# A change to a kernel

A Trainium2 kernel in raw Bass. Each change is traced through the code before it is run; then its result is given, and at the end why.

## The inputs

From the reference program:

~~~python
D_MODEL = 1024
BATCH = 1
SEQ = 512
DEPTH = 1
DEC_BATCH = 1
DEC_SEQ = 1024
PAST_LEN = 128
N_MEM = 256
GRID_W = 64
HEAD_DIM = 64
D_MIX = D_MODEL
D_SGU = D_MIX // 2
SGU_HEADS = D_SGU // HEAD_DIM
D_NA = D_MIX - D_SGU
NA_HEADS = D_NA // HEAD_DIM
D_IN = 2 * D_SGU + 3 * D_NA
CHUNK = 128
NA_KH_MAX = 8
NA_KW = 16
NA_QCOLS = 16
NA_KCOLS = 2 * NA_KW
N_COL_BLOCKS = GRID_W // NA_QCOLS
XA_HEADS = 4
XA_HEAD_DIM = 128
D_XA = XA_HEADS * XA_HEAD_DIM
N_GROUPS = 4
EXPERTS_PER_GROUP = 8
N_EXPERTS = N_GROUPS * EXPERTS_PER_GROUP
TOP_K_IN_GROUP = 2
D_EXPERT = 128
EPS = 1e-6
kernel_name = 'hymba_gmlp_natten_hmoe_encoder'
_drawn_inputs = setup_inputs
def setup_inputs(seed: int = 0) -> dict:
    key = jax.random.key(seed)
    ks = jax.random.split(key, 32)
    nrm = lambda k, shape, s: jax.random.normal(k, shape, jnp.float32) * s
    gain = lambda k, shape: 1.0 + 0.02 * jax.random.normal(k, shape, jnp.float32)
    L = DEPTH
    return {
        'x_prompt': nrm(ks[0], (BATCH, SEQ, D_MODEL), 1.0),
        'x_sample': nrm(ks[1], (DEC_BATCH, DEC_SEQ, D_MODEL), 1.0),
        'mem_prompt': nrm(ks[2], (BATCH, N_MEM, D_MODEL), 1.0),
        'mem_sample': nrm(ks[3], (DEC_BATCH, N_MEM, D_MODEL), 1.0),
        'g_mix': gain(ks[4], (L, D_MODEL)),
        'w_in': nrm(ks[5], (L, D_MODEL, D_IN), D_MODEL ** -0.5),
        'g_sgu_v': gain(ks[6], (L, D_SGU)),
        'sgu_w': nrm(ks[7], (L, SGU_HEADS, CHUNK, CHUNK), CHUNK ** -0.5),
        'sgu_b': 1.0 + nrm(ks[8], (L, SGU_HEADS, CHUNK), 0.02),
        'na_rpb': nrm(ks[9], (L, NA_HEADS, 2 * NA_KH_MAX - 1, 2 * NA_KW - 1), 0.1),
        'g_out_a': gain(ks[10], (L, D_SGU)),
        'g_out_b': gain(ks[11], (L, D_NA)),
        'w_out': nrm(ks[12], (L, D_MIX, D_MODEL), D_MIX ** -0.5),
        'g_xattn': gain(ks[13], (L, D_MODEL)),
        'g_mem': gain(ks[14], (L, D_MODEL)),
        'w_xq': nrm(ks[15], (L, D_MODEL, D_XA), D_MODEL ** -0.5),
        'w_xkv': nrm(ks[16], (L, D_MODEL, 2 * D_XA), D_MODEL ** -0.5),
        'w_xo': nrm(ks[17], (L, D_XA, D_MODEL), D_XA ** -0.5),
        'g_moe': gain(ks[18], (L, D_MODEL)),
        'w_router_group': nrm(ks[19], (L, D_MODEL, N_GROUPS), D_MODEL ** -0.5),
        'w_router_expert': nrm(ks[20], (L, D_MODEL, N_EXPERTS), D_MODEL ** -0.5),
        'w_exp_gate': nrm(ks[21], (L, N_EXPERTS, D_MODEL, D_EXPERT), D_MODEL ** -0.5),
        'w_exp_up': nrm(ks[22], (L, N_EXPERTS, D_MODEL, D_EXPERT), D_MODEL ** -0.5),
        'w_exp_down': nrm(ks[23], (L, N_EXPERTS, D_EXPERT, D_MODEL), D_EXPERT ** -0.5),
        'g_final': gain(ks[24], (D_MODEL,)),
    }
def setup_inputs(seed=0):
    import zlib
    import numpy as np
    out = dict(_drawn_inputs(seed))
    spreads = {}
    factors = {'g_sgu_v': 3.302,
     'sgu_b': 3.382,
     'g_out_a': 2.897,
     'g_out_b': 2.825,
     'g_xattn': 8.0,
     'g_mem': 5.429,
     'g_final': 8.114,
     'g_moe': 8.0}
    for name, (base, spread) in spreads.items():
        noise = np.random.default_rng([zlib.crc32(name.encode()), seed]).standard_normal(out[name].shape)
        drawn = base * np.exp(spread * noise) if base else spread * noise
        out[name] = __import__('jax').numpy.asarray(drawn.astype(out[name].dtype))
    for name, factor in factors.items():
        out[name] = (out[name] * factor).astype(out[name].dtype)
    return out
~~~

## The kernel

This version passes the check below. Parts that the changes do not touch are left out, as marked.

~~~python
import concourse.bass as bass
from concourse import mybir
from contextlib import ExitStack
F32 = mybir.dt.float32
F32R = mybir.dt.float32r
I32 = mybir.dt.int32
ALU = mybir.AluOpType
ACT = mybir.ActivationFunctionType
AX = mybir.AxisListType.X
P = 128
D = 1024
KT = D // P
SEQ_P, SEQ_S = 512, 1024
T = SEQ_P + SEQ_S
NT = T // P
# ... lines 16 to 18 left out
HALF = 512
NH = 8
HD = 64
# ... lines 22 to 30 left out
NG, EPG = 4, 8
NE = NG * EPG
FE = 128
# ... lines 34 to 40 left out
NOVER = (2 * T + NE * (P - 1)) // P - NE
NOVER += 4 - NOVER % 4
NBLK = NE + NOVER
TG = 4
RING = 6
W_RING = 10
OVER_SLOTS = (2, 6, 8, 9, 0, 1)
AHEAD = 6
def hymba_encoder(nc, a, y_prompt, y_sample):
    ctx = ExitStack()
    with ctx:
        def sem(name):
            return ctx.enter_context(nc.semaphore(name))
        def pair(name):
            return [sem(f"{name}_{j}") for j in range(2)]
        used = [0]
        def at(kb, *shape, dt=F32):
            used[0] += 1
            base = nc.sbuf_base + (-nc.sbuf_base) % 32
            return nc.alloc_sbuf_tensor_at(f"at_{kb}_{used[0]}".replace(".", "_"), [P, *shape], dt, offset=base + int(kb * 1024))[:]
        bank = [ctx.enter_context(nc.psum_tensor(f"bank{i}", [P, 512], F32)) for i in range(8)]
        def dram(name, shape, dt=F32):
            return nc.dram_tensor(name, shape, dt, kind="Internal").ap()
        y_mix = dram("y_mix", [T, 2 * HALF])
# ... lines 65 to 72 stand in the diff
        g_mix, g_xattn, g_mem, g_out = (small[:, 8 * n:8 * n + 8] for n in range(4))
        sgu_b = small[:, 40:48]
        neg_half = small[:, 48:49]
        eps = small[:, 49:50]
        ms = small[:, 64:96]
        ms_eps = small[:, 96:128]
        rs = small[:, 128:160]
# ... lines 80 to 112 left out
        H = at(0, NT, D)
# ... lines 114 to 142 left out
        q_x = [at(kb, XH, CH) for kb in (152, 160, 194)]
# ... lines 144 to 146 left out
        gm_row = at(188, D)
        r_T = [at(144 + 4 * j, KT, P) for j in range(2)]
# ... lines 149 to 166 stand in the diff
        gates = [at(187.75 + 0.0625 * n, NT) for n in range(4)]
        r11 = at(168, NE, NT - 1)
        r23 = at(170, NOVER, NE)
        over_one, over_at_one = at(168, NT, NE), at(169.5, NT, NE)
        over_e_sums = [at(173 + 0.125 * n, NE) for n in range(4)]
# ... lines 172 to 185 stand in the diff
        iota_blk = at(187.5, NBLK)
        slots_kb = [48, 60, 108, 0, 12, 24, 84, 36, 72, 96]
        w_gu = [at(kb, 2, KT, FE) for kb in slots_kb]
        w_gu_lo = [at(kb, 2, KT, FE, dt=F32R) for kb in slots_kb]
        w_dn = [at(kb + 8, D) for kb in slots_kb]
        w_gu_hi = [at(kb, 2, KT, FE, dt=F32R) for kb in (194, 160)]
        x_g = [at(120 + 4 * j, D) for j in range(RING)]
# ... lines 193 to 195 left out
        y_st = [at(176 + 4 * j, D) for j in range(2)]
# ... lines 197 to 203 stand in the diff
        g_mix_here = sem("g_mix_here")
        xT_stored, xT_here = pair("xT_stored"), [sem(f"xT_here_{n}") for n in range(NCH)]
        consts_here = sem("consts_here")
        sgu_w_gv_here = sem("sgu_w_gv_here")
        x_here = pair("x_here")
        w_qk_here = w_in_here[1]
        bias_here = sem("bias_here")
        vals_here = pair("vals_here")
# ... lines 212 to 218 stand in the diff
        g_sgu_t, sgu_evac = sem("g_sgu_t"), sem("sgu_evac")
        v_done, u_done, v_gelu, u_gelu, v_sq, v_rs, vn_ready, mix_done, mix_bias, ya_mul, ya_sq, vya_eps, ya_rs, yan_ready = (
            sem(n) for n in ("v_done", "u_done", "v_gelu", "u_gelu", "v_sq", "v_rs", "vn_ready", "mix_done",
                             "mix_bias", "ya_mul", "ya_sq", "vya_eps", "ya_rs", "yan_ready"))
        att_done, att_copied = sem("att_done"), sem("att_copied")
        chunk2_done, qk_done, qk_evac_v, qk_evac_s = sem("chunk2_done"), pair("qk_done"), pair("qk_evac_v"), pair("qk_evac_s")
        hi_made, lo_made = sem("hi_made"), sem("lo_made")
        diag_ready, s_done, s_biased, p_exp, s_rcp = (
            sem(n) for n in ("diag_ready", "s_done", "s_biased", "p_exp", "s_rcp"))
        pt_done, pt_evac_s, pt_evac_v, o_done, o_evac = (
            sem(n) for n in ("pt_done", "pt_evac_s", "pt_evac_v", "o_done", "o_evac"))
        w_out_here, w_kv_xo_here, w_xq_rt_here = (sem(n) for n in ("w_out_here", "w_kv_xo_here", "w_xq_rt_here"))
        rows_here, xr_here = pair("rows_here"), pair("xr_here")
        yb_ready, yt_done = pair("yb_ready"), pair("yt_done")
        yT_evac, wo_done, h_added = sem("yT_evac"), sem("wo_done"), pair("h_added")
        mem_here = sem("mem_here")
        n_sq, n_eps, n_rs, n_ready, nt_done, nt_evac = (sem(n) for n in ("n_sq", "n_eps", "n_rs", "n_ready", "nt_done", "nt_evac"))
        xn_stored = [sem(f"xn_stored_{n}") for n in range(4)]
        h_moved = sem("h_moved")
        mm_done, mm_evac = sem("mm_done"), sem("mm_evac")
        sx_done, sx_max, sx_neg, px_exp, sx_rcp, px_ready, ptx_done, ptx_evac = (
            sem(n) for n in ("sx_done", "sx_max", "sx_neg", "px_exp", "sx_rcp", "px_ready", "ptx_done", "ptx_evac"))
        route, route_exp, exp_done, chosen, count_done, slot_ready = (
            sem(n) for n in ("route", "route_exp", "exp_done", "chosen", "count_done", "slot_ready"))
        slots_done, table_ready = (
            sem(n) for n in ("slots_done", "table_ready"))
        w_e_here = [sem(f"w_e_here_{n}") for n in range(W_RING)]
        xg_here = [sem(f"xg_here_{n}") for n in range(RING)]
        xgt_done, xg_hi, xg_lo, gu_done, e_silu, e_act, act_turned, act_evac, y_done, y_evac_s, y_evac_v = (
# ... lines 248 to 257 stand in the diff
        stages = []
# ... lines 259 to 273 left out
            return calls + [(mm, "route", tiles[-1])]
# ... lines 275 to 451 left out
        def tiles(eng, body, pairs=NT // 2):
# ... lines 453 to 468 left out
        def _(sp):
# ... lines 470 to 618 left out
            sp.dma_start(w_rt[:, :, 0:NG], a["w_router_group"][0].rearrange("(k p) n -> p k n", p=P)).then_inc(w_xq_rt_here, 16)
            sp.dma_start(w_rt[:, :, NG:], a["w_router_expert"][0].rearrange("(k p) n -> p k n", p=P)).then_inc(w_xq_rt_here, 16)
            def load_gate_up(e, n):
                one = slice(e, e + 1) if isinstance(e, int) else bass.ds(e, 1)
                sp.dma_start(w_gu[n][:, 0], a["w_exp_gate"][0, one].rearrange("e (p k) f -> p (e k) f", p=P)).then_inc(w_e_here[n], 16)
                sp.dma_start(w_gu[n][:, 1], a["w_exp_up"][0, one].rearrange("e (p k) f -> p (e k) f", p=P)).then_inc(w_e_here[n], 16)
            def load_down(e, n):
                one = slice(e, e + 1) if isinstance(e, int) else bass.ds(e, 1)
                sp.dma_start(w_dn[n], a["w_exp_down"][0, one].rearrange("e p d -> (e p) d")).then_inc(w_e_here[n], 16)
# ... lines 628 to 633 left out
            sp.wait_ge(mm_done, n_groups["q", NCH - 1, XH - 1] + 1)
# ... lines 635 to 641 stand in the diff
            for t in range(2 * TPC):
# ... lines 643 to 646 left out
            sp.wait_ge(h_moved, 16 * 2 * TPC)
# ... lines 648 to 652 left out
            sp.wait_ge(h_moved, 16 * 9)
# ... lines 654 to 659 left out
            sp.wait_ge(h_moved, 16 * NT)
# ... lines 661 to 667 left out
            for e in range(W_RING, NE):
                sp.wait_ge(gu_done, e - W_RING + 1)
# ... lines 670 to 676 stand in the diff
                sp.wait_ge(y_done, b - RING + 1)
# ... lines 678 to 705 stand in the diff
        @blk.gpsimd
        def _(pool):
# ... lines 708 to 714 left out
            def rsqrt(col, squares, n_sq, eps_sem, n_eps, out_sem):
                pool.wait_ge(squares, n_sq)
                pool.tensor_tensor(ms_eps[:, col:col + 1], ms[:, col:col + 1], eps, ALU.add).then_inc(eps_sem, 1)
                pool.wait_ge(eps_sem, n_eps)
                pool.tensor_tensor(rs[:, col:col + 1], ms_eps[:, col:col + 1], neg_half, ALU.pow).then_inc(out_sem, 1)
# ... lines 720 to 771 left out
            def rsqrt_pair(i, j):
                n = i + 1 + NT // 2
                rsqrt(j, x_sq[j], n, x_eps, NT + 2 * i + j + 1, x_rs[j])
            pool.wait_ge(diag_ready, 2 * NPAIR * NKG)
            tiles(pool, lambda i, j, last: rsqrt_pair(i, j))
            def routing_constants():
# ... lines 778 to 784 stand in the diff
                pool.memset(before, 1.0).then_inc(pool_made, 1)
                pool.memset(ones, 1.0).then_inc(pool_made, 1)
                pool.memset(so_far[:, 0], 0.0).then_inc(pool_made, 1)
                pool.wait_ge(pool_made, MADE_ROUTE - 1)
# ... lines 789 to 798 left out
            pool.wait_ge(pool_made, MADE_ROUTE + RING)
            pool.wait_ge(table_ready, 1)
            for j in range(4):
                pool.wait_ge(xn_stored[j], 16 * NT // 4)
            def gather(b):
                pool.indirect_dma_start(out=x_g[b % RING], out_offset=None, in_=xn_moe,
                                        in_offset=bass.IndirectOffsetOnAxis(ap=slot_src[:, b:b + 1], axis=0),
                                        bounds_check=T - 1, oob_is_err=False).then_inc(xg_here[b % RING], 16)
# ... lines 807 to 821 stand in the diff
            for b in range(NE, NBLK):
                with pool.If(used > b - NE):
                    if b + RING < NBLK:
                        pool.wait_ge(xgt_done, 2 * (b + 1))
                        gather(b + RING)
# ... lines 827 to 833 stand in the diff
                first = isinstance(i, int) and i == 0
                if first:
                    act.wait_ge(rows_here[j], 16)
# ... lines 837 to 842 left out
                nc.scalar.activation(x_junk0 if first else x_junk, x_in[j], ACT.Square,
                                     scale=D ** -0.5, accum_out=ms[:, j:j + 1]).then_inc(x_sq[j], 1)
# ... lines 845 to 876 left out
            def tile_work(i, j, last):
# ... lines 878 to 890 left out
                nc.scalar.activation(sq_junk, v_g, ACT.Square, scale=HALF ** -0.5,
                                     accum_out=ms[:, 2:3]).then_inc(v_sq, 1)
# ... lines 893 to 905 left out
                nc.scalar.activation(sq_junk, y_a, ACT.Square, scale=HALF ** -0.5,
                                     accum_out=ms[:, 3:4]).then_inc(ya_sq, 1)
# ... lines 908 to 925 left out
            def head_pair(hp):
                base = NSTEP * hp
                def exps(s):
                    width = len(NA_GROUPS[s // 2][0]) * P
                    for n in range(2):
                        act.wait_ge(s_biased, 2 * (base + s) + n + 1)
                        p = na_p[s % 2][:, n, 0:width]
                        nc.scalar.activation(p, p, ACT.Exp, bias=na_st[:, 2 * (s % 2) + n:2 * (s % 2) + n + 1], scale=-1.0,
                                             accum_out=na_st[:, 4 + 2 * (s % 2) + n:5 + 2 * (s % 2) + n]).then_inc(p_exp, 1)
# ... lines 935 to 950 left out
            def square_y(i, j):
                act.wait_ge(rows_here[j], 16 * (i + 2))
                act.wait_ge(x_sq[1 - j], NT // 2 + i + j)
                nc.scalar.activation(yb_junk, y_cat[j][:, HALF:], ACT.Square, scale=HALF ** -0.5,
                                     accum_out=ms[:, j:j + 1]).then_inc(x_sq[j], 1)
# ... lines 956 to 999 left out
            for what, n in order:
                if what == "sq":
# ... lines 1002 to 1011 left out
                    nc.scalar.activation(norm_rows(n), H[:, t], ACT.Square, scale=D ** -0.5,
                                         accum_out=ms[:, norm_col(n):norm_col(n) + 1]).then_inc(n_sq, 1)
# ... lines 1014 to 1039 left out
                elif what == "S":
# ... lines 1041 to 1043 left out
                    for h in range(2):
                        k = 2 * (n % 4) + h
                        nc.scalar.activation(p_x[n % 4][:, h], bank[6 + n % 2][:, h * N_MEM:(h + 1) * N_MEM], ACT.Exp,
                                             bias=xa_st[:, 8 + k:9 + k], scale=XA_SCALE,
                                             accum_out=xa_st[:, 16 + k:17 + k]).then_inc(px_exp, 1)
# ... lines 1049 to 1079 left out
            def evac_y(b, j, half):
                act.wait_ge(y_done, b + 1)
                act.wait_ge(y_sent[j], 16 * half)
                nc.scalar.activation(y_st[j][:, 0:HALF], bank[5][:], ACT.Copy).then_inc(y_evac_s, 1)
# ... lines 1084 to 1096 left out
            def overflow(b, j, n, i, half):
                silu(b, j)
# ... lines 1099 to 1111 stand in the diff
            nc.vector.memset(bias_src, MASKED).then_inc(fill_made, 1)
            def scale_x(i, j):
                dve.wait_ge(x_rs[j], i + 1)
                nc.vector.tensor_scalar(x_in[j], x_in[j], rs[:, j:j + 1], None, ALU.mult).then_inc(xs_ready[j], 1)
            def evac_xT(i, j):
# ... lines 1117 to 1121 left out
                for n in range(2):
                    g = g_mix[:, 4 * n:4 * n + 4].unsqueeze(2).to_broadcast([P, 4, P])
                    nc.vector.tensor_tensor(x_T[j][:, 4 * n:4 * n + 4], bank[n][:].rearrange("p (k t) -> p k t", k=4), g,
                                            ALU.mult).then_inc(xf_evac, 1)
# ... lines 1126 to 1265 left out
            def add_rows(i, j, last, last_pair):
# ... lines 1267 to 1287 left out
                for n in range(2):
                    cols = slice(n * HALF, (n + 1) * HALF)
# ... lines 1290 to 1296 left out
            def step(ins):
                done[0] += 1
                ins.then_inc(route, 1)
                dve.wait_ge(route, done[0])
            def over_tokens(v, n):
                return v.unsqueeze(2).to_broadcast([P, v.shape[1], n])
# ... lines 1303 to 1309 left out
            g_one, g_tmp = rs8[0][:, :, 0:NG], rs8[1][:, :, 0:NG]
            e_sel, e_sel2, e_tmp, one1, one2 = rs8[2:7]
            by_group = "p t (g e) -> p t g e"
            def choose(g, part):
                tiles = slice(TG * g, TG * (g + 1))
# ... lines 1315 to 1327 left out
                elif part == 2:
                    step(nc.vector.scalar_tensor_tensor(e_sel2, one1, -3.0e38, e_sel, ALU.mult, ALU.add))
                    step(nc.vector.tensor_reduce(e_max2, e_sel2, AX, ALU.max))
                    first_max(one2, e_sel2, e_max2, first_e, e_tmp, e_best2)
                    diff = nc.vector.tensor_tensor(logit[:, tiles, NG], e_max2, e_max, ALU.subtract)
                    if g == 2:
# ... lines 1334 to 1342 stand in the diff
                            step(added)
                    added.then_inc(chosen, 1)
                    dve.wait_ge(chosen, g + 1)
            def place_tokens(g):
# ... lines 1347 to 1364 stand in the diff
                    lo(n)
# ... lines 1366 to 1373 left out
                elif what == "pre":
                    dve.wait_ge(n_rs, n + 1)
# ... lines 1376 to 1394 left out
                elif what == "mm":
# ... lines 1396 to 1398 left out
                    if kind == "xo":
                        t, half = which
                        cols = slice(half * HALF, (half + 1) * HALF)
# ... lines 1402 to 1416 left out
                elif what == "S":
# ... lines 1418 to 1423 left out
                    nc.vector.tensor_scalar(xa_st[:, 8 + k:10 + k], xa_st[:, k:k + 2], -XA_SCALE, None, ALU.mult).then_inc(sx_neg, 1)
                elif what == "px":
# ... lines 1426 to 1428 left out
                    dve.wait_ge(sx_rcp, n + 1)
# ... lines 1430 to 1438 stand in the diff
                e_exp = logit[:, :, NG]
                g_sum, g_top, e_sum, e_rcp = gates
                dve.wait_ge(exp_done, 1)
                step(nc.vector.tensor_reduce(g_sum, logit[:, :, 0:NG], AX, ALU.add))
                step(nc.vector.reciprocal(g_top, g_sum))
                step(nc.vector.tensor_scalar(e_sum, e_exp, 1.0, None, ALU.add))
# ... lines 1445 to 1450 stand in the diff
                                             iota_j.unsqueeze(1).to_broadcast([P, NE, NT - 1]), ALU.is_gt))
                step(nc.vector.tensor_reduce(n_over, r11, AX, ALU.add))
                step(nc.vector.tensor_tensor_scan(over_incl, ones[:, 0:NE], n_over, 0.0, ALU.mult, ALU.add))
                step(nc.vector.tensor_tensor(over_at, over_incl, n_over, ALU.subtract))
# ... lines 1455 to 1466 left out
            def overflow_first_block(k):
                step(nc.vector.tensor_tensor(over_one, over_tokens(first_of[:, k], NE), iota_e.unsqueeze(1).to_broadcast([P, NT, NE]), ALU.is_equal))
                step(nc.vector.tensor_tensor(over_at_one, over_one, over_at.unsqueeze(1).to_broadcast([P, NT, NE]), ALU.mult))
                step(nc.vector.tensor_reduce(at_f[:, k], over_at_one, AX, ALU.add))
            def overflow_index():
                step(nc.vector.scalar_tensor_tensor(index_f, at_f, float(P), block_f, ALU.mult, ALU.add))
                step(nc.vector.tensor_tensor(index_f, index_f, is_over, ALU.mult))
                step(nc.vector.tensor_scalar(index_f, index_f, float(-P), None, ALU.add))
# ... lines 1475 to 1494 stand in the diff
                elif b == 2:
                    overflow_places()
                elif b in (3, 4):
# ... lines 1498 to 1506 left out
            def split_xg(b):
                for h in range(2):
                    dve.wait_ge(xg_hi, 2 * b + h + 1)
                    nc.vector.tensor_tensor(x_gT_lo[b % 2][:, 4 * h:4 * h + 4], bank[h][:].rearrange("p (k t) -> p k t", k=4),
                                            x_gT_hi[b % 2][:, 4 * h:4 * h + 4].bitcast(F32), ALU.subtract).then_inc(xg_lo, 1)
# ... lines 1512 to 1514 left out
                nc.vector.tensor_copy(x_gT[j][:, 4:8], bank[1][:].rearrange("p (k t) -> p k t", k=4)).then_inc(xg_lo, 2)
# ... lines 1516 to 1531 stand in the diff
                    split_xg(b + 1)
# ... lines 1533 to 1541 left out
            evac_y(NE - 1, (NE - 1) % 2, (NE - 1) // 2)
            def overflow(b, j, n, i, half):
# ... lines 1544 to 1566 stand in the diff
            def transpose_x(i, j):
                pe.wait_ge(xs_ready[j], i + 1)
# ... lines 1569 to 1672 left out
            def head_pair(hp):
                base = NSTEP * hp
                def scores(s):
# ... lines 1676 to 1680 left out
                    for n in range(2):
                        block = 2 * (s % 2) + n
# ... lines 1683 to 1750 left out
            for what, n in stages:
# ... lines 1752 to 1762 left out
                elif what == "count":
                    if n == 0:
                        pe.wait_ge(pool_made, MADE_ROUTE)
                        pe.wait_ge(px_exp, 2 * 8 * NCH)
                    pe.wait_ge(chosen, n + 1)
                    pe.wait_ge(slot_ready, 3 * n)
                    rank = bank[6][:, 0:TG * NE]
                    nc.tensor.matmul(rank, before, chosen_e[:, TG * n:TG * (n + 1)].rearrange("p t e -> p (t e)"), start=True, stop=False)
                    nc.tensor.matmul(rank, ones, so_far[:, TG * n:TG * (n + 1)].rearrange("p t e -> p (t e)"),
                                     start=False, stop=True).then_inc(count_done, 1)
                elif what == "slots":
# ... lines 1774 to 1780 stand in the diff
                    kind, *which = groups[n]
# ... lines 1782 to 1786 left out
                    if kind == "k_mem":
                        h, seq = which
                        pe.wait_ge(lo_made, max(lo_at["w_xk", h], lo_at["mem", 2 * seq + 1]) + 1)
                        cols = slice(h * P, (h + 1) * P)
# ... lines 1791 to 1799 left out
                    elif kind == "q":
                        c, h = which
                        pe.wait_ge(lo_made, max(lo_at["w_xq", h], lo_at["h", TPC * c + TPC - 1, 1]) + 1)
                        cols = slice(h * P, (h + 1) * P)
# ... lines 1804 to 1811 left out
                    elif kind == "xo":
# ... lines 1813 to 1815 left out
                        rows, cols = slice(t % TPC * P, (t % TPC + 1) * P), slice(half * HALF, (half + 1) * HALF)
# ... lines 1817 to 1826 left out
                        mm = nc.tensor.matmul(b if kind == "route" else b[:], w, x, start=(k == 0), stop=(k == len(steps) - 1))
# ... lines 1828 to 1839 left out
                elif what == "PT":
# ... lines 1841 to 1843 left out
                    for h in range(2):
                        for m in range(2):
                            last = nc.tensor.transpose(bank[2 + n % 2][:, (2 * h + m) * P:(2 * h + m + 1) * P],
# ... lines 1847 to 1856 stand in the diff
                pe.wait_ge(xg_here[n], 16 * (r + 1))
                pe.wait_ge(xg_hi, 2 * b)
# ... lines 1859 to 1863 left out
            def gate_up(b):
# ... lines 1865 to 1867 left out
                if b >= 2:
                    pe.wait_ge(e_act, b - 1)
# ... lines 1870 to 1885 left out
            def down(b, j, slot):
# ... lines 1887 to 1891 left out
                mm.then_inc(y_done, 1)
# ... lines 1893 to 1902 left out
            def overflow(b, j, n, i, half):
                slot, n_loads = over_weights(n, i)
                gate_up_whole(b, j, slot, n_loads)
# ... lines 1906 to 1912 stand in the diff
          "g_out_a", "g_out_b", "w_out", "g_xattn", "g_mem", "w_xq", "w_xkv", "w_xo", "g_moe", "w_router_group",
# ... lines 1914 to 1928 left out
~~~

## The check

Each version is built for the chip and then run in the instruction-level simulator with its race detector on. The run must end, and the outputs must be finite and agree with the reference within bounds. A version can fail by a data race, a semaphore race, a deadlock, NaN or inf, wrong values, a read of memory that it has not written, or a refusal by the build. The simulator fills memory that was never written with NaN and refuses most reads of bytes that still belong to an earlier tile.

## Change 1, to the kernel above

~~~diff
--- before.py
+++ after.py
@@ -65,8 +65,7 @@
         v_att = dram("v_att", [T, HALF])
         rpb_pad = dram("rpb_pad", [NH * 15, 96])
         xn_moe = dram("xn_moe", [T, D])
-        y_tok = dram("y_tok", [2 * T, D])
-        h_kept = dram("h_kept", [T, D])
+        h_sum = dram("h_sum", [T, D])
         xT_hi_all, xT_lo_all = dram("xT_hi_all", [P, KT, T]), dram("xT_lo_all", [P, KT, T])
         ident = at(192, P)
         small = at(192.5, 224)
@@ -149,18 +148,18 @@
         w_rt = at(202, KT, NG + NE)
         logit = at(203.25, NT, NG + NE)
         gate = at(205, 2, NT)
+        gate_slot = at(206.5, NBLK)
         rank_of, first_of = at(205.25, 2, NT), at(205.375, 2, NT)
         slot_src = at(205.5, NBLK, dt=I32)
-        slot_dst = at(206.5, NBLK, dt=I32)
-        second = at(206.75, NBLK)
         over_e = at(205.75, NOVER, dt=I32)
         over_n = at(206.25, 1, dt=I32)
         chosen_e = at(152, NT, NE)
         so_far = at(153.5, NT + 1, NE)
-        one = [at(kb, 2, TG, NE) for kb in (155.25, 164.25)]
+        one = [at(kb, 2, TG, NE) for kb in (155.25, 164.25, 165.25)]
         sel = at(156.25, TG, NE)
         one_rank = at(156.75, 2, TG, NE)
-        in_place = [at(158 + 2 * k, TG, P, dt=F32R) for k in range(2)]
+        in_place = [[at(kb + 2 * k, TG, P, dt=F32R) for k in range(2)] for kb in (158, 176, 180)]
+        in_gate = [at(kb, 2, TG, NE) for kb in (166.25, 162, 170)]
         in_block = at(162, 2, TG, NE, dt=F32R)
         rs8 = [at(163 + 0.125 * n, TG, EPG) for n in range(8)]
         rs1 = [at(164 + 0.03125 * n, TG) for n in range(8)]
@@ -172,14 +171,14 @@
         over_f = at(173.5, NOVER)
         rank_i, place_i = (at(kb, 2, NT, dt=I32) for kb in (174, 174.125))
         over_small = [at(174.25 + 0.125 * n, 2, NT) for n in range(5)]
-        over_place = [at(188 + 2 * n, TG, P, dt=F32R) for n in range(2)]
-        over_block = [at(175 + 0.5 * n, TG, NOVER, dt=F32R) for n in range(2)]
+        over_place = [at(188 + 2 * n, TG, P) for n in range(2)]
+        over_block = [at(171 + n, TG, 2, NOVER) for n in range(2)]
         iota_e = at(193.375, NE)
         iota_b = at(193.5, NOVER)
         iota_j = at(193.625, NT - 1)
         first_g = at(193.6875, NG)
         first_e = at(193.75, EPG)
-        token = at(193.8125, 2, 2 * NT)[:, :, 0:NT]
+        token = at(193.8125, NT)
         before = at(184.25, P)
         ones = at(184.75, P)
         iota_p = at(187, P)
@@ -197,7 +196,7 @@
         silu_g = [at(184 + 0.5 * j, FE) for j in range(2)]
         e_out = [at(185 + 0.5 * j, FE) for j in range(2)]
         act_T = [at(186 + 0.5 * j, P) for j in range(2)]
-        y_g = [[at(48 + 8 * t + 4 * n, D) for n in range(2)] for t in range(NT)]
+        out_rows, out_junk = ([at(48 + 8 * t + 4 * n, D) for t in range(NT)] for n in range(2))
         gf_row = at(188, D)
         blk = ctx.enter_context(nc.Block())
         w_in_here = [pair(f"w_in_here_{n}") for n in range(3)]
@@ -212,7 +211,7 @@
         v_stored, ya_stored = pair("v_stored"), pair("ya_stored")
         na_stored = pair("na_stored")
         pool_made, fill_made = (sem(n) for n in ("pool_made", "fill_made"))
-        MADE_CONST, MADE_BIAS, MADE_ZERO, MADE_ROUTE = 4, 6, 8, 21
+        MADE_CONST, MADE_BIAS, MADE_ZERO, MADE_ROUTE = 4, 6, 8, 20
         x_sq, x_rs, xs_ready, xt_done = (pair(n) for n in ("x_sq", "x_rs", "xs_ready", "xt_done"))
         x_eps = sem("x_eps")
         xf_evac = sem("xf_evac")
@@ -248,10 +247,10 @@
             sem(n) for n in ("xgt_done", "xg_hi", "xg_lo", "gu_done", "e_silu", "e_act", "act_turned", "act_evac",
                              "y_done", "y_evac_s", "y_evac_v"))
         y_sent = pair("y_sent")
-        f_add, f_out = sem("f_add"), sem("f_out")
-        yg_here, out_sent = [*rows_here, *(sem(f"yg_here_{n}") for n in range(2, AHEAD))], sem("out_sent")
-        def yg_count(t):
-            return (16 + 16 * NT // 2 if t % AHEAD < 2 else 0) + 32 * (t // AHEAD + 1)
+        f_out = sem("f_out")
+        sum_here, out_sent = [*rows_here, *(sem(f"sum_here_{n}") for n in range(2, AHEAD))], sem("out_sent")
+        def sum_count(t):
+            return (16 + 16 * NT // 2 if t % AHEAD < 2 else 0) + 16 * (t // AHEAD + 1)
         TPC = CH // P
         norms = [("mem", n) for n in range(4)] + [("h", t) for t in range(NT)] + [("moe", t) for t in range(NT)]
         groups = []
@@ -635,7 +634,7 @@
             sp.dma_start(gm_row, a["g_moe"][0].partition_broadcast(P)).then_inc(consts_here, 16)
             def keep_rows(t):
                 sp.wait_ge(mm_evac, n_groups["xo", t, 1] + 1)
-                sp.dma_start(h_kept[t * P:(t + 1) * P], H[:, t]).then_inc(h_moved, 16)
+                sp.dma_start(h_sum[t * P:(t + 1) * P], H[:, t]).then_inc(h_moved, 16)
             def load_expert(e):
                 load_gate_up(e, e % W_RING)
                 load_down(e, e % W_RING)
@@ -670,7 +669,7 @@
                 load_gate_up(e, e % W_RING)
                 sp.wait_ge(y_done, e - W_RING + 1)
                 load_down(e, e % W_RING)
-            sp.wait_ge(table_ready, 4)
+            sp.wait_ge(table_ready, 2)
             def load_overflow(b, j, n, i, half):
                 slot, _ = over_weights(n, i)
                 e = sp.value_load(over_e[0:1, bass.ds(b - NE, 1)], min_val=0, max_val=NE - 1)
@@ -678,28 +677,24 @@
                 load_gate_up(e, slot)
                 load_down(e, slot)
             overflow_blocks(sp, load_overflow)
-            sp.wait_ge(y_done, 28)
-            for t in range(NT):
-                sp.dma_start(H[:, t], h_kept[t * P:(t + 1) * P]).then_inc(h_moved, 16)
             sp.dma_start(gf_row, a["g_final"].partition_broadcast(P)).then_inc(consts_here, 16)
             used = sp.value_load(over_n[0:1, 0:1], min_val=0, max_val=NOVER)
             sp.wait_ge(y_sent[0], 16 * (NE // 2) + 16 * ((used + 1) // 2))
             sp.wait_ge(y_sent[1], 16 * (NE // 2) + 16 * (used // 2))
-            def load_y(t):
-                for k in range(2):
-                    sp.dma_start(y_g[t][k], y_tok[k * T + t * P:k * T + (t + 1) * P]).then_inc(yg_here[t % AHEAD], 16)
+            def load_sum(t):
+                sp.dma_start(H[:, t], h_sum[t * P:(t + 1) * P]).then_inc(sum_here[t % AHEAD], 16)
             for t in range(AHEAD):
-                load_y(t)
+                load_sum(t)
             for t in range(NT):
                 if t + AHEAD < NT:
-                    sp.wait_ge(yg_here[t], yg_count(t))
-                    load_y(t + AHEAD)
+                    sp.wait_ge(sum_here[t], sum_count(t))
+                    load_sum(t + AHEAD)
                 sp.wait_ge(f_out, t + 1)
                 g, base = t // 2, 0 if t < SEQ_P // P else SEQ_P // GTOK
                 y = y_prompt if t < SEQ_P // P else y_sample
                 y = y[0, (g - base) * GTOK:(g - base + 1) * GTOK].rearrange("(r n c) d -> n c r d", n=4, c=QC)
                 for n in range(2):
-                    sp.dma_start(y[2 * (t % 2) + n], y_g[t][0][n * HD:(n + 1) * HD]).then_inc(out_sent, 16)
+                    sp.dma_start(y[2 * (t % 2) + n], out_rows[t][n * HD:(n + 1) * HD]).then_inc(out_sent, 16)
             sp.wait_ge(out_sent, 32 * NT)
             for j in range(4):
                 sp.wait_ge(xn_stored[j], 16 * NT // 4)
@@ -778,7 +773,7 @@
                 pool.wait_ge(mm_done, n_groups["q", NCH - 1, XH - 1] + 1)
                 for dst, pattern, base, cm in ((iota_e, [[P, NE]], 0, 0), (iota_b, [[1, NOVER]], 0, 0),
                                                (iota_j, [[P, NT - 1]], P, 0), (first_g, [[-1, NG]], NG, 0),
-                                               (first_e, [[-1, EPG]], EPG, 0), (token[:, 0], [[P, NT]], -2 * T, 1), (token[:, 1], [[P, NT]], -T, 1),
+                                               (first_e, [[-1, EPG]], EPG, 0), (token, [[P, NT]], -T, 1),
                                                (iota_p, [[1, P]], 0, 0), (iota_blk, [[P, NBLK]], 0, 0)):
                     pool.iota(dst, pattern=pattern, base=base, channel_multiplier=cm,
                               allow_small_or_imprecise_dtypes=True).then_inc(pool_made, 1)
@@ -807,15 +802,17 @@
             def scatter(b):
                 pool.wait_ge(y_evac_s, b + 1)
                 pool.wait_ge(y_evac_v, b + 1)
-                pool.indirect_dma_start(out=y_tok, out_offset=bass.IndirectOffsetOnAxis(ap=slot_dst[:, b:b + 1], axis=0), in_=y_st[b % 2],
-                                        in_offset=None, bounds_check=2 * T - 1, oob_is_err=False).then_inc(y_sent[b % 2], 16)
+                if b > 0:
+                    pool.wait_ge(y_sent[(b - 1) % 2], 16 * ((b - 1) // 2 + 1))
+                pool.indirect_dma_start(out=h_sum, out_offset=bass.IndirectOffsetOnAxis(ap=slot_src[:, b:b + 1], axis=0), in_=y_st[b % 2],
+                                        in_offset=None, bounds_check=T - 1, oob_is_err=False, compute_op=ALU.add).then_inc(y_sent[b % 2], 16)
             for b in range(RING):
                 gather(b)
-            pool.wait_ge(table_ready, 2)
+            pool.wait_ge(h_moved, 16 * NT)
             for b in range(NE):
                 pool.wait_ge(xgt_done, 2 * (b + 1))
                 if b + RING == NE:
-                    pool.wait_ge(table_ready, 4)
+                    pool.wait_ge(table_ready, 2)
                 gather(b + RING)
                 scatter(b)
             used = pool.value_load(over_n[0:1, 0:1], min_val=0, max_val=NOVER)
@@ -827,7 +824,7 @@
                     scatter(b)
             for t in range(NT):
                 n = len(norms) + t
-                rsqrt(4 + n % 2, n_sq, n + 1, n_eps, n + 1, n_rs)
+                rsqrt(16 + t, n_sq, n + 1, n_eps, n + 1, n_rs)
         @blk.scalar
         def _(act):
             def square_x(i, j):
@@ -1099,13 +1096,13 @@
                 copy_xg(b + 1, 1 - j)
                 evac_act(b, j)
                 evac_y(b, j, half)
-            act.wait_ge(table_ready, 4)
+            act.wait_ge(table_ready, 2)
             overflow_blocks(act, overflow)
             for t in range(NT):
-                act.wait_ge(f_add, 2 * (t + 1))
+                act.wait_ge(sum_here[t % AHEAD], sum_count(t))
                 n = len(norms) + t
-                nc.scalar.activation(y_g[t][1], H[:, t], ACT.Square, scale=D ** -0.5,
-                                     accum_out=ms[:, 4 + n % 2:5 + n % 2]).then_inc(n_sq, 1)
+                nc.scalar.activation(out_junk[t], H[:, t], ACT.Square, scale=D ** -0.5,
+                                     accum_out=ms[:, 16 + t:17 + t]).then_inc(n_sq, 1)
         @blk.vector
         def _(dve):
             nc.vector.memset(pad_t, MASKED).then_inc(fill_made, 1)
@@ -1334,9 +1331,9 @@
                         diff.then_inc(route_exp, 1)
                 else:
                     for k, one_e in ((0, one1), (1, one2)):
-                        step(nc.vector.tensor_tensor(one[g % 2][:, k].rearrange(by_group, g=NG), g_one.unsqueeze(3).to_broadcast([P, TG, NG, EPG]),
+                        step(nc.vector.tensor_tensor(one[g][:, k].rearrange(by_group, g=NG), g_one.unsqueeze(3).to_broadcast([P, TG, NG, EPG]),
                                                      one_e.unsqueeze(2).to_broadcast([P, TG, NG, EPG]), ALU.mult))
-                    step(nc.vector.tensor_tensor(chosen_e[:, tiles], one[g % 2][:, 0], one[g % 2][:, 1], ALU.add))
+                    step(nc.vector.tensor_tensor(chosen_e[:, tiles], one[g][:, 0], one[g][:, 1], ALU.add))
                     for t in range(TG * g, TG * (g + 1)):
                         added = nc.vector.tensor_tensor(so_far[:, t + 1], so_far[:, t], chosen_e[:, t], ALU.add)
                         if t < TG * (g + 1) - 1:
@@ -1347,18 +1344,18 @@
                 tiles = slice(TG * g, TG * (g + 1))
                 dve.wait_ge(count_done, g + 1)
                 rank = bank[6][:, 0:TG * NE].rearrange("p (t e) -> p t e", t=TG)
-                step(nc.vector.tensor_tensor(one_rank, one[g % 2], rank.unsqueeze(1).to_broadcast([P, 2, TG, NE]), ALU.mult))
+                step(nc.vector.tensor_tensor(one_rank, one[g], rank.unsqueeze(1).to_broadcast([P, 2, TG, NE]), ALU.mult))
                 step(nc.vector.tensor_reduce(rank_of[:, :, tiles], one_rank, AX, ALU.add))
                 dve.wait_ge(slots_done, g)
                 for k in range(2):
-                    nc.vector.tensor_tensor(in_place[k], over_tokens(rank_of[:, k, tiles], P), iota_p.unsqueeze(1).to_broadcast([P, TG, P]),
+                    nc.vector.tensor_tensor(in_place[g][k], over_tokens(rank_of[:, k, tiles], P), iota_p.unsqueeze(1).to_broadcast([P, TG, P]),
                                             ALU.is_equal).then_inc(slot_ready, 1)
                     if k == 0:
-                        nc.vector.tensor_tensor(in_block, one[g % 2], token[:, :, tiles].unsqueeze(3).to_broadcast([P, 2, TG, NE]),
+                        nc.vector.tensor_tensor(in_block, one[g], token[:, tiles].unsqueeze(1).unsqueeze(3).to_broadcast([P, 2, TG, NE]),
                                                 ALU.mult).then_inc(slot_ready, 1)
             def keep_experts(g):
                 experts = iota_e.unsqueeze(1).unsqueeze(1).to_broadcast([P, 2, TG, NE])
-                step(nc.vector.tensor_tensor(one_rank, one[g % 2], experts, ALU.mult))
+                step(nc.vector.tensor_tensor(one_rank, one[g], experts, ALU.mult))
                 step(nc.vector.tensor_reduce(first_of[:, :, TG * g:TG * (g + 1)], one_rank, AX, ALU.add))
             for what, n in order:
                 if what == "lo":
@@ -1430,9 +1427,7 @@
                     r = xa_st[:, 24 + k:26 + k].unsqueeze(2).to_broadcast([P, 2, N_MEM])
                     nc.vector.tensor_tensor(p_x[n % 4], p_x[n % 4], r, ALU.mult).then_inc(px_ready, 1)
             dve.wait_ge(slots_done, 3)
-            step(nc.vector.tensor_scalar(second[:, 0:NE], bank[7][:, 0:NE], float(-T), float(T), ALU.is_ge, ALU.mult))
-            nc.vector.scalar_tensor_tensor(slot_src[:, 0:NE], bank[7][:, 0:NE], float(2 * T), second[:, 0:NE], ALU.add, ALU.subtract).then_inc(table_ready, 1)
-            nc.vector.tensor_scalar(slot_dst[:, 0:NE], bank[7][:, 0:NE], float(2 * T), None, ALU.add).then_inc(table_ready, 1)
+            nc.vector.tensor_scalar(slot_src[:, 0:NE], bank[7][:, 0:NE], float(T), None, ALU.add).then_inc(table_ready, 1)
             n_over, over_incl, over_at, _ = over_e_sums
             place_f, block_f, is_over, at_f, index_f = over_small
             def gate_values():
@@ -1445,6 +1440,9 @@
                 step(nc.vector.reciprocal(e_rcp, e_sum))
                 step(nc.vector.tensor_tensor(gate[:, 0], g_top, e_rcp, ALU.mult))
                 step(nc.vector.tensor_tensor(gate[:, 1], gate[:, 0], e_exp, ALU.mult))
+            def place_gates(g):
+                gates_of = gate[:, :, TG * g:TG * (g + 1)].unsqueeze(3).to_broadcast([P, 2, TG, NE])
+                nc.vector.tensor_tensor(in_gate[g], one[g], gates_of, ALU.mult).then_inc(slot_ready, 1)
             def count_overflow():
                 dve.wait_ge(count_done, 4)
                 step(nc.vector.tensor_tensor(r11, bank[6][:, P:P + NE].unsqueeze(2).to_broadcast([P, NE, NT - 1]),
@@ -1475,20 +1473,18 @@
             def overflow_slots(n):
                 k, tiles = n % 2, slice(TG * (n // 2), TG * (n // 2 + 1))
                 if n >= 2:
-                    dve.wait_ge(slots_done, 3 + n - 1)
+                    dve.wait_ge(slots_done, 4 + n - 1)
                 nc.vector.tensor_tensor(over_place[n % 2], over_tokens(place_f[:, k, tiles], P), iota_p.unsqueeze(1).to_broadcast([P, TG, P]),
                                         ALU.is_equal).then_inc(slot_ready, 1)
-                step(nc.vector.tensor_tensor(over_block[n % 2], over_tokens(index_f[:, k, tiles], NOVER),
+                block, block_gate = (over_block[n % 2][:, :, half] for half in range(2))
+                step(nc.vector.tensor_tensor(block, over_tokens(index_f[:, k, tiles], NOVER),
                                              iota_blk[:, 0:NOVER].unsqueeze(1).to_broadcast([P, TG, NOVER]), ALU.is_equal))
-                nc.vector.tensor_tensor(over_block[n % 2], over_block[n % 2].bitcast(F32), over_tokens(token[:, k, tiles], NOVER),
-                                        ALU.mult).then_inc(slot_ready, 1)
+                step(nc.vector.tensor_tensor(block_gate, block, over_tokens(gate[:, k, tiles], NOVER), ALU.mult))
+                nc.vector.tensor_tensor(block, block, over_tokens(token[:, tiles], NOVER), ALU.mult).then_inc(slot_ready, 1)
             def overflow_table():
-                dve.wait_ge(slots_done, 3 + 6)
-                cols = slice(NE, NBLK)
-                step(nc.vector.tensor_scalar(second[:, cols], bank[7][:, P:P + NOVER], float(-T), float(T), ALU.is_ge, ALU.mult))
-                nc.vector.scalar_tensor_tensor(slot_src[:, cols], bank[7][:, P:P + NOVER], float(2 * T), second[:, cols],
-                                               ALU.add, ALU.subtract).then_inc(table_ready, 1)
-                nc.vector.tensor_scalar(slot_dst[:, cols], bank[7][:, P:P + NOVER], float(2 * T), None, ALU.add).then_inc(table_ready, 1)
+                dve.wait_ge(slots_done, 4 + 6)
+                step(nc.vector.tensor_copy(gate_slot[:, NE:NBLK], bank[7][:, P + NOVER:P + 2 * NOVER]))
+                nc.vector.tensor_scalar(slot_src[:, NE:NBLK], bank[7][:, P:P + NOVER], float(T), None, ALU.add).then_inc(table_ready, 1)
             def overflow_work(b):
                 if b == 1:
                     overflow_experts()
@@ -1516,16 +1512,21 @@
             def gated(b, j):
                 dve.wait_ge(e_silu, b + 1)
                 dve.wait_ge(act_turned, b - 1 if not isinstance(b, int) or b >= 1 else 0)
-                nc.vector.tensor_tensor(e_out[j], silu_g[j], bank[2 + j][:, FE:2 * FE], ALU.mult).then_inc(e_act, 1)
+                one_gate = gate_slot[:, b:b + 1] if isinstance(b, int) else gate_slot[:, bass.ds(b, 1)]
+                nc.vector.scalar_tensor_tensor(e_out[j], silu_g[j], one_gate, bank[2 + j][:, FE:2 * FE], ALU.mult, ALU.mult).then_inc(e_act, 1)
             def evac_y(b, j, half):
                 dve.wait_ge(y_done, b + 1)
                 dve.wait_ge(y_sent[j], 16 * half)
                 nc.vector.tensor_copy(y_st[j][:, HALF:], bank[6][:]).then_inc(y_evac_v, 1)
+            gate_values()
+            for g in range(NT // TG):
+                place_gates(g)
             for h in range(2):
                 split_expert(0, h)
+            count_overflow()
+            dve.wait_ge(slots_done, 4)
+            step(nc.vector.tensor_copy(gate_slot[:, 0:NE], bank[7][:, NE:2 * NE]))
             keep_experts(2)
-            gate_values()
-            count_overflow()
             split_xg(0)
             for b in range(NE):
                 if b + 1 < NE:
@@ -1544,23 +1545,13 @@
                 gated(b, j)
                 copy_xg(b + 1, 1 - j)
                 evac_y(b, j, half)
-            dve.wait_ge(table_ready, 4)
+            dve.wait_ge(table_ready, 2)
             overflow_blocks(dve, overflow)
             dve.wait_ge(consts_here, 16 * 7)
-            dve.wait_ge(h_moved, 16 * 2 * NT)
-            def add_experts(t):
-                dve.wait_ge(yg_here[t % AHEAD], yg_count(t))
-                for k in range(2):
-                    if k == 1:
-                        dve.wait_ge(f_add, 2 * t + 1)
-                    nc.vector.scalar_tensor_tensor(H[:, t], y_g[t][k], gate[:, k, t:t + 1], H[:, t], ALU.mult, ALU.add).then_inc(f_add, 1)
-            add_experts(0)
             for t in range(NT):
-                if t + 1 < NT:
-                    add_experts(t + 1)
-                dve.wait_ge(n_rs, len(norms) + t + 1)
                 n = len(norms) + t
-                nc.vector.scalar_tensor_tensor(y_g[t][0], H[:, t], rs[:, 4 + n % 2:5 + n % 2], gf_row, ALU.mult, ALU.mult).then_inc(f_out, 1)
+                dve.wait_ge(n_rs, n + 1)
+                nc.vector.scalar_tensor_tensor(out_rows[t], H[:, t], rs[:, 16 + t:17 + t], gf_row, ALU.mult, ALU.mult).then_inc(f_out, 1)
         @blk.tensor
         def _(pe):
             pe.wait_ge(pool_made, MADE_CONST)
@@ -1774,7 +1765,7 @@
                     for k in range(2):
                         pe.wait_ge(slot_ready, 3 * n + 2 + k)
                         for t in range(TG):
-                            last = nc.tensor.matmul(bank[7][:, 0:NE], in_place[k][:, t], in_block[:, k, t],
+                            last = nc.tensor.matmul(bank[7][:, 0:NE], in_place[n][k][:, t], in_block[:, k, t],
                                                     start=(n == 0 and k == 0 and t == 0), stop=(n == 2 and k == 1 and t == TG - 1))
                     last.then_inc(slots_done, 1)
                 elif what == "mm":
@@ -1847,10 +1838,17 @@
                                                        p_x[n % 4][:, h, m * P:(m + 1) * P], ident)
                     last.then_inc(ptx_done, 1)
             nc.tensor.matmul(bank[6][:, P:P + NE], ones, so_far[:, NT], start=True, stop=True).then_inc(count_done, 1)
+            for g in range(NT // TG):
+                pe.wait_ge(slot_ready, 9 + g + 1)
+                for k in range(2):
+                    for t in range(TG):
+                        last = nc.tensor.matmul(bank[7][:, NE:2 * NE], in_place[g][k][:, t].bitcast(F32), in_gate[g][:, k, t],
+                                                start=(g == 0 and k == 0 and t == 0), stop=(g == 2 and k == 1 and t == TG - 1))
+            last.then_inc(slots_done, 1)
             def overflow_slots(n):
-                pe.wait_ge(slot_ready, 9 + 2 * (n + 1))
+                pe.wait_ge(slot_ready, 12 + 2 * (n + 1))
                 for t in range(TG):
-                    last = nc.tensor.matmul(bank[7][:, P:P + NOVER], over_place[n % 2][:, t], over_block[n % 2][:, t],
+                    last = nc.tensor.matmul(bank[7][:, P:P + 2 * NOVER], over_place[n % 2][:, t], over_block[n % 2][:, t].rearrange("p h b -> p (h b)"),
                                             start=(n == 0 and t == 0), stop=(n == 5 and t == TG - 1))
                 last.then_inc(slots_done, 1)
             def transpose_xg(b, n, r):
@@ -1906,7 +1904,7 @@
                 transpose_xg(b + 1, *over_rows(n + 1, i))
                 transpose_act(b, j)
                 down(b, j, slot)
-            pe.wait_ge(table_ready, 4)
+            pe.wait_ge(table_ready, 2)
             overflow_blocks(pe, overflow)
         return nc
 INPUTS = ["x_prompt", "x_sample", "mem_prompt", "mem_sample", "g_mix", "w_in", "g_sgu_v", "sgu_w", "sgu_b", "na_rpb",
~~~

### Trace

1. Hunks in order.
 - DRAM: `y_tok`, `h_kept` give way to `h_sum` [T, D].
 - SBUF: `gate_slot` at 206.5; `slot_dst` and `second` go; third `one` at 165.25; `in_place` per group (158, 176, 180); `in_gate` at 166.25, 162, 170; `over_place` becomes F32; `over_block` at 171 and 172 with two halves; `token` one row; `out_rows`/`out_junk` replace `y_g`.
 - Semaphores: `MADE_ROUTE` 20; `f_add` gone; `yg_here` becomes `sum_here`; `table_ready` ends at 2.
 - SP: `keep_rows` fills `h_sum`; `load_sum` replaces the reload and `load_y`.
 - Pool: one iota fewer; scatter adds into `h_sum`; final rsqrt columns are 16+t.
 - ACT: final squares wait on `sum_here`.
 - DVE: `place_gates`, gate copies, gated product, new final loop.
 - PE: gate matmuls into bank 7 columns 32 to 63, overflow matmuls 48 wide, `slots_done` shifted by one.

2. Constants: T=1536, NT=12, NOVER=23+1=24, NBLK=56. The iota list falls from 9 to 8 entries, so 21 to 20 agrees. `token` takes 48 bytes from 193.8125 and ends before the region at 194. `gate_slot` takes 224 bytes in `slot_dst`'s old place, ending at 206.72.

3. Slot numbers. `token` is -T+128t+p, and `slot_src` adds T. An empty slot has sum 0 and so index 1536, above `bounds_check=T - 1`; both gather and scatter skip it. Its gate is 0. An expert's block names a token once, since the two choices of a token are different experts, so one accumulating DMA never repeats a row.

4. Can two accumulating scatters overlap? The Trainium skill (DMA) says an accumulate beside another write of the same bytes loses one, unless the earlier semaphore is awaited. For b=1 the added wait is `y_sent[0]` >= 16; b=2 waits `y_sent[1]` >= 16; b=31 waits `y_sent[0]` >= 256; b=32 waits `y_sent[1]` >= 256. Inside the overflow `If`, block b-1 ran whenever block b does. The chain is complete. The first add follows `pool.wait_ge(h_moved, 16 * NT)`, so all base rows are in DRAM. The reload follows both `y_sent` totals. DRAM is ordered.

5. `slot_ready`: place_tokens gives 9, place_gates 10, 11, 12, and overflow 14 to 24. PE waits `9 + g + 1` and `12 + 2 * (n + 1)`. `slots_done`: 3, then 4, then 5 to 10. DVE at n=2 waits 5, which covers n=0's read of the same `over_place` buffer; the table waits 10. `table_ready` 1 and 2 match every changed wait.

6. Bank 7: can PE write gate columns while DVE reads columns 0 to 31 for `slot_src`? PE waits `slot_ready` 10, raised by a DVE instruction behind that read, with the stepped `gate_values` in between; VectorE is strict FIFO. The next PE write to the bank follows the `gate_slot` copy, again through `slot_ready`. The new `start=True` clears bits of the bank, not data (the Trainium skill, PSUM), and columns 0 to 31 accumulate no further. Nothing collides.

7. Deadlock: does PE's wait for the gates close a cycle? DVE's `gate_values` needs `exp_done`, raised by ACT from `route_exp`, which precedes. It formerly stood before `split_xg(0)` too; now it stands also before `split_expert(0, h)`. ACT's line for the exp is left out. A cycle would need that exp to sit behind something that waits for DVE's low part; no printed line shows one.

8. Aliases of the new buffers.
 - `in_gate[1]` at 162 is `in_block`; DVE waits `slots_done` 3 before writing it.
 - `in_gate[2]` at 170 to 171 lies under `r23` and the tail of `over_at_one`; those are overflow work, after DVE's `slots_done` 4 wait. `r11` ends at 169.375.
 - `over_block` at 171 to 172.75 lies under `r23` (170 to 173), used by the earlier overflow steps on the same engine.
 - `in_place[1]` and `[2]` occupy 176 to 184, which is `y_st`. Its writers wait `y_done`, raised by PE after the gate matmuls; matmuls complete in order. Any tenant of 176 to 184 during routing is in left-out lines.

9. `w_gu_hi[1]` covers 160 to 168, and `one[1]`, `one[2]`, two `in_gate` buffers and `in_place[0][1]` now live there past `slots_done` 3. Could expert 1's high part land early? If DVE writes it, the loop stands after `keep_experts(2)` and the `slots_done` 4 wait. If another engine writes it, the wait is in left-out lines. An ACT write after block 0's high part would follow `xgt_done`, hence the gate matmuls, leaving only `keep_experts(2)`'s read of `one[2]` exposed. It stays open as a possibility, not a finding.

10. Operands. `scalar_tensor_tensor(e_out[j], silu_g[j], one_gate, bank[2 + j]...)` has one SBUF tensor, one PSUM tensor and a [P, 1] pointer scalar: at most one PSUM input, legal. Gate matmuls are F32 against F32 through the bitcast; the overflow rhs is a contiguous 48-column row. The accumulating DMA is on gpsimd, the queue the skill requires. `gate_slot[:, 0:NE]` is written before the loop, and 32 to 55 before `table_ready` 2. Scaling before the down projection is linear, so the value is the same.

11. The end. Removed `y_done` 28 guarded H's reuse of weight slots; both `y_sent` waits now imply every down product, so H at 0 to 48 is free. `gf_row` at 188 overlaps `over_place`; SP has passed `table_ready` 2, after `slots_done` 10. `sum_count(0)` is 112+16=128 and for t=6 is 144; t=2 gives 16, t=11 gives 32. SP waits t before t+6 is issued. ACT reads H[:, t] after that; DVE follows through `n_sq`, Pool and `n_rs`. Columns 16 to 27 fit the 32-wide `ms`, `ms_eps`, `rs`. `out_junk[11]` ends at 144. Unused gathers into 120 to 144 are issued ahead of the last scatter, as the removed `y_g` writes also faced; the printed lines add no new hazard beyond a change of writer.

12. Weighing: counts, banks, DRAM ordering and values agree. The riskiest new access is the accumulating scatter into `h_sum`, closed by `pool.wait_ge(y_sent[(b - 1) % 2], 16 * ((b - 1) // 2 + 1))`. The remaining doubt is a race over 160 to 168 or 176 to 184 with unseen lines. The forecast is a pass.

Verdict before the run: it passes the check (chance of passing: 70 in 100).

### Result

The version passed the check. It also gave the right result on a Trainium2 chip.

## Why change 1 passed

A near version failed with a data race:

~~~text
PsumBankConflict: PSUM bank conflict (core 0): PE WRITE(bank6) and the earlier DVE READ(bank6) both use PSUM bank 6, partitions 0-31, and nothing orders them: the earlier instruction is DVE instruction #998 and engine PE is only synchronized with DVE instructions through #997.
Prior Instruction I-6336 : DVE TensorTensor wait:S[count_done]>=4 out=[dt.float32@at_168_184_232_set:[[352, 128], [1, 352]]] in=[dt.float32@bank6_set+128:[[512, 128], [1, 32], [0, 11]], dt.float32@at_193_625_208_256_set:[[11, 128], [0, 32], [1, 11]]] op=AluOpType.is_gt  update:S[route]++1
[cut]
~~~

From that version to this one (the hunks that bear on the fault; 5 others are left out):

~~~diff
--- before.py
+++ after.py
@@ -1478,17 +1477,15 @@
                 nc.vector.tensor_tensor(over_place[n % 2], over_tokens(place_f[:, k, tiles], P), iota_p.unsqueeze(1).to_broadcast([P, TG, P]),
                                         ALU.is_equal).then_inc(slot_ready, 1)
-                step(nc.vector.tensor_tensor(over_block[n % 2], over_tokens(index_f[:, k, tiles], NOVER),
+                block, block_gate = (over_block[n % 2][:, :, half] for half in range(2))
+                step(nc.vector.tensor_tensor(block, over_tokens(index_f[:, k, tiles], NOVER),
                                              iota_blk[:, 0:NOVER].unsqueeze(1).to_broadcast([P, TG, NOVER]), ALU.is_equal))
-                step(nc.vector.tensor_tensor(over_gate[n % 2], over_block[n % 2].bitcast(F32), over_tokens(gate[:, k, tiles], NOVER), ALU.mult))
-                nc.vector.tensor_tensor(over_block[n % 2], over_block[n % 2].bitcast(F32), over_tokens(token[:, tiles], NOVER),
-                                        ALU.mult).then_inc(slot_ready, 1)
+                step(nc.vector.tensor_tensor(block_gate, block, over_tokens(gate[:, k, tiles], NOVER), ALU.mult))
+                nc.vector.tensor_tensor(block, block, over_tokens(token[:, tiles], NOVER), ALU.mult).then_inc(slot_ready, 1)
             def overflow_table():
                 dve.wait_ge(slots_done, 4 + 6)
-                step(nc.vector.tensor_copy(gate_slot[:, NE:NBLK], bank[7][:, P + NE:P + NE + NOVER]))
+                step(nc.vector.tensor_copy(gate_slot[:, NE:NBLK], bank[7][:, P + NOVER:P + 2 * NOVER]))
                 nc.vector.tensor_scalar(slot_src[:, NE:NBLK], bank[7][:, P:P + NOVER], float(T), None, ALU.add).then_inc(table_ready, 1)
             def overflow_work(b):
-                if b == 0:
-                    count_overflow()
-                elif b == 1:
+                if b == 1:
                     overflow_experts()
                 elif b == 2:
@@ -1527,4 +1524,5 @@
             for h in range(2):
                 split_expert(0, h)
+            count_overflow()
             dve.wait_ge(slots_done, 4)
             step(nc.vector.tensor_copy(gate_slot[:, 0:NE], bank[7][:, NE:2 * NE]))
~~~

The place most easily broken is DVE's read of the overflow counts in bank 6. `count_overflow` reads `bank[6][:, P:P + NE]`. The experts' output later lands in the same bank, where `evac_y` reads `bank[6][:]`.

The Trainium skill (PSUM) forbids two engines on one bank and quadrant at once, so ordering must cover the bank, not the columns.

Here `count_overflow()` stands before the `slots_done` 4 wait, hence ahead of `split_xg(0)` and block 0's `gated`. PE's first write of expert output to bank 6 needs block 0's activations, whose `e_act` DVE raises later in its strict FIFO, behind the stepped read. PE's own waits in `down` and `transpose_act` are left out.

The near version called `count_overflow` from `overflow_work(0)`, inside the block loop. Its message names that read: I-6336 waits `S[count_done]>=4`, reads bank 6 from +128 and writes `at_168`. It is DVE #998, and PE was synchronized only through #997. The PE instruction is not named; likely it is block 0's `down`. The kernel before the change was protected likewise, with `count_overflow()` before `split_xg(0)`.

The other new risk, accumulating scatters into `h_sum`, is ordered by the wait on the previous block's `y_sent`.

The trace in hindsight. Step 4 decided the forecast: every accumulating scatter waits for the one before, and the first waits for all base rows. Steps 5 and 6 closed the counts and bank 7. The trace never examined bank 6, though the diff moves `count_overflow`; that was the near version's fault. Step 7's exp, and step 9's writer of `w_gu_hi[1]`, rested on left-out lines; step 8 left earlier tenants of 176 to 184 to them, and step 11 leaned partly on what the removed `y_g` writes faced. The pass settles these doubts for the simulator's checks, and the chip's right result was reported separately.

To carry over. When a PSUM read moves relative to a loop whose matmuls reuse that bank, check that PE's waits before its write cover, directly or through another engine's waits, an increment that the reading engine makes on that read or on a later compute instruction, even where the columns differ.
